# A change to a kernel

A Trainium2 kernel in Tile for eight cores. Each change is traced through the code before it is run; then its result is given, and at the end why.

## The inputs

From the reference program:

~~~python
D_MODEL = 1024
BATCH = 1
SEQ = 512
DEPTH = 2
N_MIXERS = 2
CHUNK = 64
RMS_EPS = 1e-6
RWKV_HEAD = 64
RWKV_HEADS = D_MODEL // RWKV_HEAD
DECAY_LORA = max(32, int(round(1.8 * D_MODEL ** 0.5 / 32)) * 32)
A_LORA = max(32, int(round(1.8 * D_MODEL ** 0.5 / 32)) * 32)
GATE_LORA = max(32, int(round(0.6 * D_MODEL ** 0.8 / 32)) * 32)
GN_EPS = 64e-5
N_SHIFT_MIX = 6
SGU_BLOCK = 128
D_SGU = D_MODEL
SGU_GROUPS = 8
SGU_GROUP_DIM = D_SGU // SGU_GROUPS
LN_EPS = 1e-5
D_FF = -(-8 * D_MODEL // (3 * 256)) * 256
N_A = (DEPTH + 1) // N_MIXERS + (0 if N_MIXERS == 2 else 0)
N_B = DEPTH // N_MIXERS
kernel_name = "rwkv7_sgu_interleaved_sandwich_trunk"
_drawn_inputs = setup_float32
def setup_float32(seed: int = 0) -> dict:
    key = jax.random.key(0)
    ks = jax.random.split(key, 32)
    D = D_MODEL
    nrm = lambda k, shape, scale: jax.random.normal(k, shape, jnp.float32) * scale
    return {
        "x": nrm(ks[0], (BATCH, SEQ, D), 1.0),
        "norm_gains": 1.0 + nrm(ks[1], (DEPTH, 4, D), 0.1),
        "rwkv_mix": jax.random.uniform(ks[2], (N_A, N_SHIFT_MIX, D), jnp.float32),
        "rwkv_w_rkv": nrm(ks[3], (N_A, 3, D, D), D ** -0.5),
        "rwkv_w0": jax.random.uniform(ks[4], (N_A, D), jnp.float32, -6.5, -1.5),
        "rwkv_w1": nrm(ks[5], (N_A, D, DECAY_LORA), D ** -0.5),
        "rwkv_w2": nrm(ks[6], (N_A, DECAY_LORA, D), 0.5 * DECAY_LORA ** -0.5),
        "rwkv_a0": nrm(ks[7], (N_A, D), 0.1),
        "rwkv_a1": nrm(ks[8], (N_A, D, A_LORA), D ** -0.5),
        "rwkv_a2": nrm(ks[9], (N_A, A_LORA, D), 0.5 * A_LORA ** -0.5),
        "rwkv_g1": nrm(ks[10], (N_A, D, GATE_LORA), D ** -0.5),
        "rwkv_g2": nrm(ks[11], (N_A, GATE_LORA, D), GATE_LORA ** -0.5),
        "rwkv_k_k": 0.85 + nrm(ks[12], (N_A, D), 0.05),
        "rwkv_k_a": 1.0 + nrm(ks[13], (N_A, D), 0.05),
        "rwkv_r_k": -0.04 + nrm(ks[14], (N_A, RWKV_HEADS, RWKV_HEAD), 0.02),
        "rwkv_gn_w": 1.0 + nrm(ks[15], (N_A, D), 0.1),
        "rwkv_gn_b": nrm(ks[16], (N_A, D), 0.02),
        "rwkv_w_o": nrm(ks[17], (N_A, D, D), D ** -0.5),
        "sgu_w_in": nrm(ks[18], (N_B, D, 2 * D_SGU), D ** -0.5),
        "sgu_b_in": nrm(ks[19], (N_B, 2 * D_SGU), 0.02),
        "sgu_ln_w": 1.0 + nrm(ks[20], (N_B, D_SGU), 0.1),
        "sgu_ln_b": nrm(ks[21], (N_B, D_SGU), 0.02),
        "sgu_ws": nrm(ks[22], (N_B, SGU_GROUPS, SGU_BLOCK, SGU_BLOCK), SGU_BLOCK ** -0.5),
        "sgu_bs": 1.0 + nrm(ks[23], (N_B, SGU_GROUPS, SGU_BLOCK), 0.1),
        "sgu_w_out": nrm(ks[24], (N_B, D_SGU, D), D_SGU ** -0.5),
        "ffn_w_gate": nrm(ks[25], (DEPTH, D, D_FF), D ** -0.5),
        "ffn_w_up": nrm(ks[26], (DEPTH, D, D_FF), D ** -0.5),
        "ffn_w_down": nrm(ks[27], (DEPTH, D_FF, D), D_FF ** -0.5),
    }
def setup_float32(seed=0):
    import zlib
    import numpy as np
    out = dict(_drawn_inputs(seed))
    spreads = {}
    factors = {'rwkv_w1': 3.001,
     'rwkv_w2': 2.974,
     'rwkv_gn_b': 2.967,
     'sgu_b_in': 4.129,
     'sgu_ln_b': 7.808}
    for name, (base, spread) in spreads.items():
        noise = np.random.default_rng([zlib.crc32(name.encode()), seed]).standard_normal(out[name].shape)
        drawn = base * np.exp(spread * noise) if base else spread * noise
        out[name] = __import__('jax').numpy.asarray(drawn.astype(out[name].dtype))
    for name, factor in factors.items():
        out[name] = (out[name] * factor).astype(out[name].dtype)
    return out
def setup_inputs():
    return {k: jnp.asarray(v).astype(jnp.bfloat16) for k, v in setup_float32(0).items()}
~~~

## The kernel

This version passes the check below. Parts that the changes do not touch are left out, as marked.

~~~python
import math
import ml_dtypes
import numpy as np
from concourse import mybir
import concourse.bass as bass
F32 = mybir.dt.float32
BF = mybir.dt.bfloat16
AF = mybir.ActivationFunctionType
OP = mybir.AluOpType
ALL = ("core_a", "core_b", "hbm")
GROUPS = [list(range(8))]
def input_shard_spec():
    return {
# ... lines 14 to 16 left out
        "rwkv_w2": (None, None, ALL),
        "rwkv_a0": (None, ALL),
        "rwkv_a2": (None, None, ALL),
# ... lines 20 to 33 left out
def kernel(tc, ins, outs):
    nc = tc.nc
    out = outs[0]
    V, S, PE, PL, SP = nc.vector, nc.scalar, nc.tensor, nc.gpsimd, nc.sync
    LAM = math.exp(-0.5)
    from contextlib import ExitStack
    with tc.sbuf_pool(name="sb", bufs=1) as pool, tc.psum_pool(name="ps", bufs=8) as pp, ExitStack() as es:
# ... lines 41 to 43 left out
        def sb(shape, dt=BF, name=None, tag=None):
            cnt[0] += 1
            name = name or f"t{cnt[0]}"
            return cur[0].tile(shape, dt, name=name, tag=tag or name)
        def keep(shape, dt=BF, name=None):
            return pool.tile(shape, dt, name=name)
        def ps(shape=(128, 512), dt=F32):
            cnt[0] += 1
            return pp.tile(list(shape), dt, name=f"ps{cnt[0]}", tag="ps")
        LNE, EXT, SIL, GEL = "natural_log_exp_and_others", "exp_and_others", "silu_and_others", "gelu_and_others"
        SETOF = {AF.Ln: (LNE,), AF.Exp: (LNE, EXT), AF.Tanh: (EXT,), AF.Silu: (SIL,), AF.Gelu: (GEL,)}
        tstate = {"set": None, "last": None, "pre": None}
        def nosync(a, b, why):
            tc.add_manual_dep(a.ins, b.ins.name, mybir.DependencyInfo(mybir.DependencyClass.NoSync, mybir.DependencyReason.DATA), reason=why)
        def table(name):
            p_ = S.preload_act_table_set(name)
# ... lines 60 to 62 left out
        def act(o, i, f, **kw):
            if f in SETOF and tstate["set"] not in SETOF[f]:
                table(SETOF[f][0])
            r_ = S.activation(o, i, f, **kw)
            if f in SETOF:
                nosync(r_, tstate["pre"], "table set")
                tstate["last"].append(r_)
            return r_
        sched = {mybir.EngineType.PE, mybir.EngineType.Activation, mybir.EngineType.DVE, mybir.EngineType.Pool}
        with tc.manual_schedule(engines=sched):
            ones = keep([128, 128], name="ones")
            V.memset(ones[:], 1.0)
            ident = keep([128, 128], name="ident")
            PL.affine_select(ident[:], ones[:], pattern=[[1, 128]], compare_op=OP.is_equal, fill=0.0, base=0, channel_multiplier=-1)
            x_sb = sb([64, 1024], name="x_sb")
            SP.dma_start(x_sb[:], ins["x"][0])
            rows = sb([14, 1024], name="rows")
            S.dma_start(rows[0:8, :], ins["norm_gains"].rearrange("i n d -> (i n) d"))
            SP.dma_start(rows[8:14, :], ins["rwkv_mix"][0])
            wl1 = sb([128, 8, 64], name="wl1")
            al1 = sb([128, 8, 64], name="al1")
            gl1 = sb([128, 8, 160], name="gl1")
            S.dma_start(wl1[:], ins["rwkv_w1"][0].rearrange("(p k) e -> p k e", p=128))
            table(LNE)
            SP.dma_start(al1[:], ins["rwkv_a1"][0].rearrange("(p k) e -> p k e", p=128))
            SP.dma_start(gl1[:], ins["rwkv_g1"][0].rearrange("(p k) e -> p k e", p=128))
            wr = sb([128, 24, 128], name="wr")
            def load_wr(c):
                SP.dma_start(wr[:, c * 8:c * 8 + 8, :], ins["rwkv_w_rkv"][0, c].rearrange("(p k) e -> p k e", p=128))
            load_wr(1)
            load_wr(0)
            load_wr(2)
            lvm = sb([128, 12, 64], name="lvm")
            wa2 = sb([128, 128], name="wa2")
            SP.dma_start(wa2[0:64, :], ins["rwkv_w2"][0])
            SP.dma_start(wa2[64:128, :], ins["rwkv_a2"][0])
            vrow = sb([16, 2, 128], name="vrow")
            V.memset(vrow[:], 0.0)
            for i, n in enumerate(["rwkv_w0", "rwkv_a0", "rwkv_k_k", "rwkv_k_a"]):
                SP.dma_start(vrow[i:i + 1, 0, :], ins[n][:, :])
            eps6 = keep([128, 1], F32, name="eps6")
            V.memset(eps6[:], 1e-6)
            hp = sb([128, 8, 66], name="hp")
            V.memset(hp[:, :, 0:1], 0.0)
# ... lines 107 to 114 stand in the diff
            for g in range(2):
                V.memset(ep[g][:, :, 0:1], 1.0)
            zer = keep([128, 128], name="zer")
            V.memset(zer[:], 0.0)
            blk = sb([128, 128], name="blk")
            V.memset(blk[:], 0.0)
            V.memset(blk[0:64, 0:64], 1.0)
            V.memset(blk[64:128, 64:128], 1.0)
            cen = sb([128, 128], name="cen")
            V.scalar_tensor_tensor(cen[:], blk[:], -1.0 / 64, ident[:], OP.mult, OP.add)
# ... lines 125 to 129 left out
            epsl = keep([128, 1], F32, name="epsl")
# ... lines 131 to 136 left out
            tab[:, 6, :] = np.tile(tab[0:64, 0, :].T, (2, 1))
            tab[:, 0, :] *= -0.5
            tab[:, 7, :] = -np.tile(t64[:, None] < t64[None, :], (2, 1)).astype(np.float32)
            tab[:, 8, :] = np.tile(t64[:, None] <= t64[None, :], (2, 1))
            tab[:, 9, :] = np.tile(np.eye(64), (2, 1))
            tab[:, 10, :] = 0.5 * tab[:, 7, :]
            tab[:, 11, :] = 0.5 * tab[:, 8, :]
            tabd = nc.inline_tensor(np.ascontiguousarray(tab.reshape(128, 768).astype(ml_dtypes.bfloat16)))
            SP.dma_start(lvm[:].rearrange("p a b -> p (a b)"), tabd[:])
            id64 = lvm[:, 9, :]
            g2 = sb([128, 2, 128], name="g2")
            SP.dma_start(g2[:, 0, :], ins["rwkv_g2"][0, 0:128, :])
            SP.dma_start(g2[0:32, 1, :], ins["rwkv_g2"][0, 128:160, :])
            for i, n in enumerate(["rwkv_gn_w", "rwkv_gn_b", "sgu_ln_w", "sgu_ln_b"]):
                SP.dma_start(vrow[i:i + 1, 1, :], ins[n][:, :])
            SP.dma_start(vrow[4:5, 1, :], ins["rwkv_r_k"].rearrange("o h n -> o (h n)"))
            pid_s = SP.partition_id()
            burow = keep([1, 128], name="burow")
            SP.dma_start(burow[:], ins["sgu_b_in"][:, bass.ds(pid_s * 128, 128)])
            wz = sb([128, 512], name="wz")
            PL.memset(wz[:], 0.0)
            def warm(n):
                pz_ = ps()
                for _ in range(n):
                    PE.matmul(pz_[:], lhsT=ones[:], rhs=wz[:], start=True, stop=True)
# ... lines 162 to 164 left out
            def square_of(z):
                sq = sb([128, 512])
                act(sq[:], z, AF.Square)
                return sq
            def rstd_of(sq):
                pm = ps([128, 64])
                for k in range(8):
                    PE.matmul(pm[:], lhsT=ones[:], rhs=sq[:, k * 64:(k + 1) * 64], start=(k == 0), stop=(k == 7))
                ln = sb([128, 64], F32)
                act(ln[:], pm[:], AF.Ln, bias=eps6[:], scale=1.0 / 1024)
                rs = sb([128, 64], F32)
                act(rs[:], ln[:], AF.Exp, scale=-0.5)
                return rs[:].unsqueeze(1).to_broadcast([128, 8, 64])
            def prenorm(xT, i, n):
                sq = square_of(xT[:])
                xg = sb([128, 8, 64], F32)
                V.tensor_tensor(xg[:], v3(xT[:]), gain(i, n), OP.mult)
# ... lines 182 to 185 left out
            def postnorm(z, xT, i, n):
# ... lines 187 to 193 left out
                V.tensor_tensor(xn[:], t[:].rearrange("p k t -> p (k t)"), xT[:], OP.add)
                return xn
            def gather(dst, dst_all, src, pat):
                with tc.collective(replica_groups=GROUPS, shared_outs=[dst_all], sems=1) as cc:
                    (recv,) = cc.sems
                    inc = cc.remote_dma_broadcast_einops(dst, src, remote_sem=recv, repeat=pat)
                    cc.wait_inc(recv, inc, acquire=[dst_all])
            def a2a(dst, src, pat):
                with tc.collective(replica_groups=GROUPS, shared_outs=[dst], sems=1) as cc:
                    (recv,) = cc.sems
                    inc = cc.remote_dma_broadcast_einops(dst, src, remote_sem=recv, rearrange=pat)
                    cc.wait_inc(recv, inc, acquire=[dst])
            px = [ps([128, 4, 64], BF) for _ in range(2)]
            for k in range(8):
                PE.transpose(px[k // 4][:, k % 4, :], x_sb[:, k::8], ident[0:64, 0:64])
            pc = ps([128, 8, 14], BF)
            for k in range(8):
                PE.transpose(pc[:, k, :], rows[:, k::8], ident[0:14, 0:14])
            cols = keep([128, 8, 14], F32, name="cols")
            V.tensor_copy(cols[:], pc[:])
            def gain(i, n):
                return cols[:, :, i * 4 + n].unsqueeze(2).to_broadcast([128, 8, 64])
            def colb(m, n):
                return cols[:, :, 8 + m].unsqueeze(2).to_broadcast([128, 8, n])
            mixB = {}
            def mix_col(m):
                mixB[m] = sb([128, 8, 66], name=f"mixB{m}")
                PL.tensor_copy(mixB[m][:], colb(m, 66))
# ... lines 222 to 225 left out
            PL.tensor_tensor(wlm[:], wl1[:], colb(3, 64), OP.mult)
            PL.tensor_tensor(alm[:], al1[:], colb(4, 64), OP.mult)
# ... lines 228 to 230 left out
            for f in range(2):
                act(v3(sq0[:])[:, 4 * f:4 * f + 4], px[f][:], AF.Square)
            for f in range(2):
                V.tensor_tensor(xg0[:, 4 * f:4 * f + 4], px[f][:], gain(0, 0)[:, 4 * f:4 * f + 4], OP.mult)
            rs0 = rstd_of(sq0)
            HF = (slice(0, 4), slice(4, 8))
            for f in HF:
                V.tensor_tensor(hp[:, f, 1:65], xg0[:, f], rs0[:, f], OP.mult)
# ... lines 239 to 249 stand in the diff
            dg5 = sb([128, 8, 65], name="dg5")
            for f in range(2):
                V.tensor_tensor(xs1[f][:], dh[:, HF[f], 0:65], mixB[1][:, HF[f], 0:65], OP.mult)
            for f in range(2):
                V.tensor_tensor(xs1[f][:], xs1[f][:], hp[:, HF[f], 1:66], OP.add)
            V.tensor_tensor(dg5[:], dh[:, :, 0:65], mixB[5][:, :, 0:65], OP.mult)
            pl = [ps([128, 65]) for _ in range(3)]
            for c, n, o, q, wa, wb in ((0, 64, 0, 0, wl1, wlm), (0, 64, 0, 64, al1, alm)):
# ... lines 258 to 272 stand in the diff
                    pend.append((cc.sems[i], inc, dst))
# ... lines 274 to 287 stand in the diff
            gn_w, gn_b, ln_w, ln_b, r_k = [vc[:, 1, i:i + 1] for i in range(5)]
            for f in range(2):
                V.tensor_tensor(xa1[f][:, :, 1:8, 0], xa1[f][:, :, 1:8, 0], xa1[f][:, :, 0:7, 64], OP.add)
            w0h = sb([128, 1], F32, name="w0h")
            V.tensor_scalar(w0h[:], w0, 0.5, None, OP.mult)
            a0h = sb([128, 1], F32, name="a0h")
            V.tensor_scalar(a0h[:], a0, 0.5, None, OP.mult)
            hka = sb([128, 1], F32, name="hka")
            V.tensor_scalar(hka[:], k_a, 0.5, None, OP.mult)
            kks = sb([128, 1], F32, name="kks")
            V.tensor_scalar(kks[:], k_k, 1024.0, None, OP.mult)
            oka = sb([128, 1], F32, name="oka")
            V.tensor_scalar(oka[:], k_a, -0.5, 1.0, OP.mult, OP.add)
            def m3(m):
                return m.unsqueeze(1).to_broadcast([128, 4, 64])
            HR = [slice(0, 64), slice(64, 128)]
            G2 = range(2)
            def fix(eng, t):
                eng.tensor_tensor(t[:, :, 1:8, 0], t[:, :, 1:8, 0], t[:, :, 0:7, 64], OP.add)
            def proj(c, g, t=None, ks=range(8)):
                if t is None:
                    t = ps([128, 256])
                for k in ks:
                    PE.matmul(t[:], lhsT=wr[:, c * 8 + k, :], rhs=xa[c][:, k, 4 * g:4 * g + 4, 0:64], start=(k == 0), stop=(k == 7))
                return t
            def f2(t):
                return t.rearrange("p c t -> p (c t)")
            for f in range(2):
                V.tensor_copy(v3(xT[:])[:, 4 * f:4 * f + 4], px[f][:])
            pk, kkr, ksq, rnx, prn = ([None] * 2 for _ in range(5))
            en, kk, aen, ka, kb, kp, Kt, rt, pr, pv, vt = ([None] * 2 for _ in range(11))
            BI = [sb([128, 4, 2, 64], name=f"BI{g}") for g in G2]
            Bt = [BI[g][:, :, 0, :] for g in G2]
            for g in G2:
                PL.tensor_copy(BI[g][:, :, 1, :], id64.unsqueeze(1).to_broadcast([128, 4, 64]))
            sg = [sb([128, 256], F32) for g in G2]
            ag = [sb([128, 256]) for g in G2]
            cs = [sb([128, 256], F32) for g in G2]
            s4 = [sb([128, 2, 2], F32) for g in G2]
            r4 = [sb([128, 2, 2], F32) for g in G2]
            def pairs(dst, lhs, rhs, start=True):
                for c in range(4):
# ... lines 330 to 360 stand in the diff
                V.tensor_copy(rnx[g][:], r4[g][:].unsqueeze(3).to_broadcast([128, 2, 2, 64]))
# ... lines 362 to 383 stand in the diff
                V.tensor_tensor_scan(cs[g][:], cmask[:], sg[g][:], 0.0, OP.mult, OP.add)
            X, XT, LT, pX, pXT, pLT, pL, pz, Z = ([None] * 2 for _ in range(9))
            KD, VV = ([sb([128, 4, 64], name=f"{n}{g}") for g in G2] for n in ("KD", "VV"))
            ARD = [sb([128, 4, 3, 64], name=f"ARD{g}") for g in G2]
            At, Rt, dg = ([ARD[g][:, :, i, :] for g in G2] for i in range(3))
            MQ = [sb([128, 4, 2, 64], name=f"MQ{g}") for g in G2]
            MT, QT = ([MQ[g][:, :, i, :] for g in G2] for i in range(2))
            PB = [sb([128, 4, 2, 64], name=f"PB{g}") for g in G2]
            PT, BD = ([PB[g][:, :, i, :] for g in G2] for i in range(2))
            RR = [sb([128, 4, 2, 64], name=f"RR{g}") for g in G2]
            RU, RA = ([RR[g][:, :, i, :] for g in G2] for i in range(2))
            def exps(g):
                en[g] = sb([128, 256])
                act(en[g][:], cs[g][:], AF.Exp, scale=LAM / 2)
                act(ep[g][:, :, 1:65], v3(cs[g][:]), AF.Exp, scale=-LAM / 2)
            def ab(g):
                kk[g] = sb([128, 256])
                V.tensor_tensor(kk[g][:], kkr[g][:], prn[g][:], OP.mult)
                aen[g] = sb([128, 256])
                V.scalar_tensor_tensor(aen[g][:], ag[g][:], 1.0, en[g][:], OP.add, OP.mult)
# ... lines 404 to 411 stand in the diff
                kp[g] = sb([128, 256])
                PL.tensor_tensor(kp[g][:], kb[g][:], ka[g][:], OP.mult)
                Kt[g] = sb([128, 4, 64])
                PL.tensor_tensor(f2(Kt[g][:]), kp[g][:], en[g][:], OP.mult)
            def scores(g):
                pLT[g], pL[g] = ps([128, 4, 64]), ps([128, 4, 2, 64])
                pairs(pLT[g], lambda r, c: Bt[g][r, c, :], lambda r, c: At[g][r, c, :])
                for c in range(4):
                    for r in HR:
                        PE.matmul(pL[g][r, c], lhsT=At[g][r, c, :], rhs=BI[g][r, c], start=True, stop=True)
            def init(g):
# ... lines 423 to 426 left out
                V.tensor_tensor(X[g], X[g], m3(id64), OP.add)
# ... lines 428 to 433 left out
            def load_x(g):
                pX[g], pXT[g] = ps([128, 4, 64]), ps([128, 4, 64])
                full(pX[g], ident[:], X[g], start=True)
                full(pXT[g], ident[:], m3(id64), start=True)
                full(pXT[g], ident[:], XT[g])
                XT[g] = sb([128, 4, 64], name=f"XTi_{g}")[:]
                act(XT[g], pXT[g][:], AF.Copy)
# ... lines 441 to 446 left out
            def x_up(g, li):
                pairs(pX[g], lambda r, c: XT[g][r, c, :], lambda r, c: Z[g][r, c, :], start=False)
                X[g] = sb([128, 4, 64], name=f"X{li}_{g}")[:]
                act(X[g], pX[g][:], AF.Copy)
            def xt_up(g, li):
# ... lines 452 to 454 left out
                act(XT[g], pXT[g][:], AF.Copy)
# ... lines 456 to 460 left out
            def evac(dst, lhs, rhs, mask=None, scale=None, defer=True):
                pt = ps([128, 4, 64])
                pairs(pt, lhs, rhs)
                if scale is not None:
                    act(dst, pt[:], AF.Copy, scale=scale)
# ... lines 466 to 474 left out
            def f_rk(g):
                PL.tensor_tensor(rk[g][:], rt[g][:], kp[g][:], OP.mult)
            def f_dg(g):
                PL.tensor_tensor(dg[g], ep[g][:, :, 64:65].to_broadcast([128, 4, 64]), m3(id64), OP.mult)
            def f_va(g):
                pv[g] = ps([128, 256])
                for k in range(4):
                    PE.matmul(pv[g][:], lhsT=wr[:, 16 + k, :], rhs=xa[2][:, k, 4 * g:4 * g + 4, 0:64], start=(k == 0), stop=False)
            def f_vb(g):
                for k in range(4, 8):
                    PE.matmul(pv[g][:], lhsT=wr[:, 16 + k, :], rhs=xa[2][:, k, 4 * g:4 * g + 4, 0:64], start=False, stop=(k == 7))
                vt[g] = sb([128, 4, 64])
                act(f2(vt[g][:]), pv[g][:], AF.Copy)
# ... lines 488 to 493 left out
            def f_ra(g):
                act(RA[g], pL[g][:, :, 1, :], AF.Copy, scale=-1.0)
            def f_mq(g):
                pt = wide(Kt[g], ARD[g][:, :, 0:2])
                late.append(lambda: V.tensor_tensor(MQ[g][:], pt[:], lvm[:, 7:9, :].unsqueeze(1).to_broadcast([128, 4, 2, 64]), OP.mult))
            def f_pb(g):
                pt = wide(Bt[g], ARD[g][:, :, 1:3])
                act(BD[g], pt[:, :, 1, :], AF.Copy, scale=0.5)
                late.append(lambda: V.tensor_tensor(PT[g], pt[:, :, 0, :], m3(lvm[:, 11, :]), OP.mult))
            def f_vv(g):
                evac(VV[g][:], lambda r, c: vt[g][r, c, :], lambda r, c: cen[r, r])
            def f_kd(g):
                evac(KD[g][:], lambda r, c: Kt[g][r, c, :], lambda r, c: dg[g][r, c, :], scale=1.0)
            def f_ru(g):
                evac(RU[g], lambda r, c: MT[g][r, c, :], lambda r, c: VV[g][r, c, :], scale=1.0)
# ... lines 509 to 518 stand in the diff
                PE.matmul(pb[g][:], lhsT=blkrk[:], rhs=rk[g][:], start=True, stop=True)
            def gb_of(g):
# ... lines 521 to 526 stand in the diff
                PE.transpose(vp[:], vrow[:, 1, :], ident[0:16, 0:16])
                act(vc[:, 1], vp[:], AF.Copy)
# ... lines 529 to 552 stand in the diff
            ab(1)
            scores(1)
# ... lines 555 to 569 stand in the diff
            for g in G2:
                f_rk(g)
            f_ra(0)
            pS = [None] * 2
            acc = dict(start=False, skip_group_check=True)
            def s_local(g):
                n = 4 - g
# ... lines 577 to 588 left out
                    x_up(g, li)
                xt_up(g, li)
                for f, q in fs:
                    f(q)
                if li < 5:
                    z_mm(g)
            def v_of(g):
# ... lines 596 to 608 stand in the diff
            WU = [sb([128, 4, 2, 64], name=f"WU{g}") for g in G2]
            U, W = ([WU[g][:, :, i, :] for g in G2] for i in range(2))
            ST = sb([128, 7, 64], name="ST")
            def wu(g):
                for f in range(2):
                    pt = ps([128, 2, 2, 64])
                    for c in range(2):
# ... lines 616 to 619 left out
                    else:
                        act(WU[g][:, 2:4], pt[:], AF.Copy)
# ... lines 622 to 628 left out
            def pg_add(g, f):
                fs = slice(2 * f, 2 * f + 2)
                V.tensor_tensor(PG[g][:, fs], pPG[g][:, fs], ARD[g][:, fs, 1:3], OP.add)
# ... lines 632 to 655 left out
            def norm_sq(q, f):
                n = YG[q][1]
                if f == 0:
                    ysq[q] = sb([128, n * 64])
                    act(ysq[q][:], f2(pY[q][:]), AF.Square)
                else:
                    pvar[q] = ps([128, n * 64])
                    PE.matmul(pvar[q][:], lhsT=blk[:], rhs=ysq[q][:], start=True, stop=True)
            def norm_y(q):
                c0, n = YG[q]
                yt[q] = sb([128, n * 64])
                V.tensor_tensor(yt[q][:], f2(pY[q][:]), gw[:, c0 * 64:(c0 + n) * 64], OP.mult)
            def norm_ln(q):
                n = YG[q][1]
                lnv[q] = sb([128, n * 64], F32)
                act(lnv[q][:], pvar[q][:], AF.Ln, bias=epsg[:], scale=1.0 / 64)
            def norm_ex(q):
                n = YG[q][1]
                rsv[q] = sb([128, n * 64])
                act(rsv[q][:], lnv[q][:], AF.Exp, scale=-0.5)
            def norm_b(q):
                c0, n = YG[q]
                o = slice(c0 * 64, (c0 + n) * 64)
                V.tensor_tensor(yt[q][:], yt[q][:], rsv[q][:], OP.mult)
                V.tensor_tensor(y4[:, o], yt[q][:], gb[:, o], OP.add)
            wu(0)
# ... lines 682 to 687 stand in the diff
            pg_add(0, 0)
            y_zero(0)
            y_zero(1)
            bdu(1)
            pg_mm(1)
            s_step(0)
            pg_add(0, 1)
# ... lines 695 to 734 left out
            yg = keep([128, 8, 64], name="yg")
            a2a(yg[:], y4[:], "R p (S t) -> S p R t")
        wo = keep([128, 8, 1024], name="wo")
        wov = ins["rwkv_w_o"][0].rearrange("(k p) e -> p k e", p=128)
        wout = keep([128, 8, 1024], name="wout")
        woutv = ins["sgu_w_out"][0].rearrange("(k p) e -> p k e", p=128)
        wgt, wup, wdn = [keep([128, 8, 352], name="wg0")], [keep([128, 8, 352], name="wu0")], [keep([128, 3, 1024], name="wd0")]
        wiu = keep([128, 8, 128], name="wiu")
        wiv = keep([128, 8, 128], name="wiv")
        bv = keep([1, 128], name="bv")
        ws_sb = keep([128, 128], name="ws_sb")
        bs_sb = keep([1, 128], name="bs_sb")
        lbrow = keep([1, 128], name="lbrow")
        def load_ffn(i):
            for wt, nm in ((wgt, "ffn_w_gate"), (wup, "ffn_w_up")):
                src = ins[nm][i].rearrange("(p k) e -> p k e", p=128)
                for q in range(2):
                    SP.dma_start(wt[i][:, 4 * q:4 * q + 4, :], src[:, 4 * q:4 * q + 4, :])
            d = ins["ffn_w_down"][i]
# ... lines 754 to 760 stand in the diff
            SP.dma_start(ws_sb[:], ins["sgu_ws"][0, 0])
            SP.dma_start(bs_sb[:], ins["sgu_bs"][0])
            SP.dma_start(lbrow[:], ins["sgu_ln_b"][:, :])
            SP.dma_start(bv[:], ins["sgu_b_in"][:, bass.ds(pid_s * 128 + 1024, 128)])
            wiw = ins["sgu_w_in"][0].rearrange("(p k) e -> p k e", p=128)
            SP.dma_start(wiu[:], wiw[:, :, bass.ds(pid_s * 128, 128)])
            SP.dma_start(wiv[:], wiw[:, :, bass.ds(pid_s * 128 + 1024, 128)])
            for q in range(4):
                SP.dma_start(wout[:, 2 * q:2 * q + 2, :], woutv[:, 2 * q:2 * q + 2, :])
        phase.close()
        cur[0] = es.enter_context(tc.sbuf_pool(name="phB", bufs=1, reuse_waits="tile"))
        wgt.append(sb([128, 8, 352], name="wg1"))
        wup.append(sb([128, 8, 352], name="wu1"))
        wdn.append(sb([128, 3, 1024], name="wd1"))
        wz2 = sb([128, 512], name="wz2")
        def warm(n):
            p_ = ps()
            for _ in range(n):
                PE.matmul(p_[:], lhsT=ones[:], rhs=wz2[:], start=True, stop=True)
        def bc(ap, n=4):
            return ap.unsqueeze(1).to_broadcast([128, n, 64])
        def halves(t):
            return [t[:, 0:4], t[:, 4:8]]
        def prep(xT, i, n, i2, n2):
            gg = sb([128, 8], F32, tag="gg")
            V.tensor_tensor(gg[:], cols[:, :, i * 4 + n], cols[:, :, i2 * 4 + n2], OP.mult)
            gq = sb([128, 8], F32, tag="gq")
            V.tensor_tensor(gq[:], cols[:, :, i * 4 + n], cols[:, :, i * 4 + n], OP.mult)
            G2 = sb([128, 8, 128], tag="G2")
            PL.tensor_copy(G2[:], gq[:].unsqueeze(2).to_broadcast([128, 8, 128]))
            sqx = sb([128, 512], tag="sqx")
            act(sqx[:], xT[:], AF.Square)
            xgp = sb([128, 8, 64], F32, tag="xgp")
            V.tensor_tensor(xgp[:], v3(xT[:]), gain(i, n), OP.mult)
            xg2 = sb([128, 8, 64], F32, tag="xg2")
            V.tensor_tensor(xg2[:], v3(xT[:]), gain(i2, n2), OP.mult)
            sx = sb([128, 64], F32, tag="sx")
            return gg, G2, xgp, xg2, sx, sqx
        def prep_sum(P):
            pm = ps([128, 64])
            for k in range(8):
                PE.matmul(pm[:], lhsT=ones[:], rhs=P[5][:, k * 64:(k + 1) * 64], start=(k == 0), stop=(k == 7))
            V.tensor_copy(P[4][:], pm[:])
        def rsqrt_of(s, square=False):
            ln = sb([128, 64], F32)
            act(ln[:], s[:], AF.Ln, bias=eps6[:], scale=1.0 / 1024)
            rs = sb([128, 64], F32)
            act(rs[:], ln[:], AF.Exp, scale=-0.5)
# ... lines 809 to 811 left out
            act(rq[:], ln[:], AF.Exp, scale=-1.0)
            return rs, rq
        KP = ((0, 2), (2, 2), (4, 4))
        def residual_h(z, P):
            gg, G2, xgp, xg2, sx, _ = P
            sq, zx, zq = sb([128, 8, 64], tag="sq"), sb([128, 8, 64], tag="zx"), sb([128, 8, 64], F32, tag="zq")
            pa, pb, pc_ = ps([128, 64]), ps([128, 64]), ps([128, 64])
            for f in range(2):
                act(halves(sq)[f], z[f][:], AF.Square)
                V.tensor_tensor(halves(zx)[f], z[f][:], halves(xgp)[f], OP.mult)
                V.tensor_tensor(halves(zq)[f], z[f][:], gg[:, 4 * f:4 * f + 4].unsqueeze(2).to_broadcast([128, 4, 64]), OP.mult)
            for f in range(2):
                for k in range(4 * f, 4 * f + 4):
                    PE.matmul(pa[:], lhsT=ones[:], rhs=sq[:, k, :], start=(k == 0), stop=(k == 7))
            for f in range(2):
                for k in range(4 * f, 4 * f + 4):
                    PE.matmul(pb[:], lhsT=G2[:, k, :], rhs=sq[:, k, :], start=(k == 0), stop=(k == 7))
                for k in range(4 * f, 4 * f + 4):
                    PE.matmul(pc_[:], lhsT=ones[:], rhs=zx[:, k, :], start=(k == 0), stop=(k == 7))
# ... lines 831 to 834 left out
            V.tensor_tensor(s1[:], s1[:], sx[:], OP.add)
            V.tensor_tensor(s2[:], s1[:], s2[:], OP.add)
            V.tensor_scalar(s2[:], s2[:], 0.0, None, OP.max)
            rs2 = rsqrt_of(s2)
            for f, eng in ((1, PL), (0, V)):
                eng.tensor_tensor(halves(zq)[f], halves(zq)[f], bc(rs[:]), OP.mult)
                eng.tensor_tensor(halves(zq)[f], halves(zq)[f], halves(xg2)[f], OP.add)
# ... lines 842 to 845 left out
        def residual_x(z, rs, xT, i, n):
# ... lines 847 to 849 left out
            PL.tensor_tensor(t[:], t[:], bc(rs[:], 8), OP.mult)
            xn = sb([128, 512], F32, tag=f"xn{(i * 2 + n // 2) % 2}")
            PL.tensor_tensor(xn[:], t[:].rearrange("p k t -> p (k t)"), xT[:], OP.add)
            return xn
        def gather2(h, nm):
            hx = [sb([128, nk, 512], name=f"{nm}{q}", tag=f"{nm[:2]}{q}") for q, (_, nk) in enumerate(KP)]
            with tc.collective(replica_groups=GROUPS, shared_outs=[t[:] for t in hx], sems=len(KP)) as cc:
                inc = [cc.remote_dma_broadcast_einops(hx[q][:], h[q][:], remote_sem=cc.sems[q], repeat="R p k t -> S p k (R t)")
                       for q in range(len(KP))]
                for q in range(len(KP)):
                    cc.wait_inc(cc.sems[q], inc[q], acquire=[hx[q][:]])
# ... lines 861 to 904 left out
        def ffn_down(i, acts):
# ... lines 906 to 908 left out
            with tc.collective(replica_groups=GROUPS, shared_outs=[t[:] for t in rec], sems=3) as cc:
# ... lines 910 to 918 left out
                for q, (d0, nd) in enumerate(PIECES):
                    for d in range(d0, d0 + nd):
# ... lines 921 to 927 left out
                        else:
                            act(part[q][:, d - d0, :], pd[d][:], AF.Copy)
                    inc.append(cc.remote_dma_broadcast_einops(rec[q][:], part[q][:], remote_sem=cc.sems[q], rearrange="R p d (S t) -> S p R d t"))
                for q in range(3):
                    cc.wait_inc(cc.sems[q], inc[q], acquire=[rec[q][:]])
            z = [ps([128, 4, 64]) for _ in range(2)]
            for q, (d0, nd) in enumerate(PIECES):
                for r in range(8):
                    PE.matmul(z[d0 // 4][:, d0 % 4:d0 % 4 + nd, :], lhsT=ident[:], rhs=rec[q][:, r], start=(r == 0), stop=(r == 7))
            return z
        with tc.manual_schedule(engines=sched):
            V.memset(wz2[:], 0.0)
            P = prep(xT, 0, 1, 0, 2)
            prep_sum(P)
            warm(2)
            z = out_proj(wo, yg)
# ... lines 944 to 946 left out
            xT = residual_x(z, rs, xT, 0, 1)
            for t in (wgt[1], wup[1]):
                for q in (0, 4):
                    PL.tensor_copy(t[0:1, q, 0:1], h[0][0:1, 0, 0:1])
            for q in (0, 2):
                PL.tensor_copy(wdn[1][0:1, q, 0:1], h[0][0:1, 0, 0:1])
            load_ffn(1)
            warm(13)
            P = prep(xT, 0, 3, 1, 0)
# ... lines 956 to 959 left out
            def sgu_consts(m):
                if m == 0:
                    p = ps([128, 1], BF)
                    PE.transpose(p[:], burow[:], ident[0:1, 0:1])
                    V.tensor_copy(bu[:], p[:])
                    p = ps([128, 128], BF)
                    PE.transpose(p[:], ws_sb[:], ident[:])
                    V.tensor_copy(wsT[:], p[:])
                    V.memset(wsT[64:128, 0:64], 0.0)
                elif m == 1:
                    p = ps([1, 128])
                    PE.matmul(p[:], lhsT=ones[:, 0:1], rhs=wsT[:], start=True, stop=True)
                    V.tensor_copy(rsrow[:], p[:])
                else:
                    p = ps([128, 128])
                    PE.matmul(p[:], lhsT=lbrow[:], rhs=rsrow[:], start=True, stop=False)
                    PE.matmul(p[:], lhsT=ones[0:1, :], rhs=bs_sb[:], start=False, stop=True)
# ... lines 977 to 982 left out
            xT = residual_x(z, rs, xT, 0, 3)
            warm(9)
            P = prep(xT, 1, 1, 1, 2)
# ... lines 986 to 989 left out
            for t in range(4):
                PE.matmul(pvt[t][:], lhsT=ones[0:1, :], rhs=bv[:], start=True, stop=False)
# ... lines 992 to 999 left out
            act(ug[:], pu_[:], AF.Gelu, bias=bu[:])
# ... lines 1001 to 1006 left out
            gather(stg[:], stg[:], st[:].rearrange("p a t -> p (a t)"), "R p e -> S p R e")
            sm = sb([128, 8], F32)
            V.tensor_reduce(sm[:], stg[:].rearrange("p r e -> p e r"), mybir.AxisListType.X, OP.add)
# ... lines 1010 to 1015 left out
            act(var[:], var[:], AF.Ln, bias=epsl[:])
# ... lines 1017 to 1036 left out
            xT = residual_x(z, rs, xT, 1, 1)
# ... lines 1038 to 1062 left out
            with tc.collective(replica_groups=GROUPS, shared_outs=[t[:] for t in og], sems=2) as cc:
                inc = [cc.remote_dma_broadcast_einops(og[q][:], xo[q][:], remote_sem=cc.sems[q], repeat="R p f -> S p R f") for q in range(2)]
                for q in range(2):
                    cc.wait_inc(cc.sems[q], inc[q], acquire=[og[q][:]])
# ... lines 1067 to 1069 left out
~~~

## The check

Each version is built for the chip and then run in the instruction-level simulator with its race detector on. The run must end, and the outputs must be finite and agree with the reference within bounds. A version can fail by a data race, a semaphore race, a deadlock, NaN or inf, wrong values, a read of memory that it has not written, or a refusal by the build. The simulator fills memory that was never written with NaN and refuses most reads of bytes that still belong to an earlier tile. Tile gives a tile its slot at its first write; tiles of one tag take their slots in the order in which the code first writes them, while other ready work may be reordered; a deadlock over slots is found when the kernel is built.

## Change 1, to the kernel above

~~~diff
--- before.py
+++ after.py
@@ -107,8 +107,9 @@
             V.memset(hp[:, :, 65:66], 0.0)
             dh = sb([128, 8, 66], name="dh")
             V.memset(dh[:, :, 65:66], 0.0)
-            lh = sb([128, 3, 65], name="lh")
-            V.memset(lh[:, 2, :], 0.0)
+            lh = sb([128, 65], name="lh")
+            lp = sb([128, 2, 65], name="lp")
+            V.memset(lp[:, 1, :], 0.0)
             mhalf = sb([128, 4], F32, name="mhalf")
             V.memset(mhalf[:], -0.5)
             ep = [sb([128, 4, 66], name=f"ep{g}") for g in range(2)]
@@ -239,11 +240,13 @@
             table(EXT)
             for f in HF:
                 V.tensor_tensor(dh[:, f, 0:65], hp[:, f, 0:65], hp[:, f, 1:66], OP.subtract)
+            xT = keep([128, 512], F32, name="xT0")
             xs = {m: sb([128, 8, 65], name=f"xs{m}") for m in (0, 2)}
             xa = {m: sb([128, 8, 8, 65], name=f"xa{m}") for m in (0, 2)}
             xs1 = [sb([128, 4, 65], name=f"xs1_{f}") for f in range(2)]
             xa1 = [sb([128, 4, 8, 65], name=f"xa1_{f}") for f in range(2)]
-            lg = sb([128, 3, 8, 65], name="lg")
+            lg = sb([128, 8, 65], name="lg")
+            lq = sb([128, 2, 8, 65], name="lq")
             def xs_of(eng, m):
                 eng.tensor_tensor(xs[m][:], dh[:, :, 0:65], mixB[m][:, :, 0:65], OP.mult)
                 eng.tensor_tensor(xs[m][:], xs[m][:], hp[:, :, 1:66], OP.add)
@@ -258,15 +261,15 @@
                 for wt, src in ((wa, hp[:, :, 1:66]), (wb, dh[:, :, 0:65])):
                     for k in range(8):
                         PE.matmul(pl[c][q:q + n, :], lhsT=wt[:, k, o:o + n], rhs=src[:, k], start=(k == 0 and wt is wa), stop=(k == 7 and wt is wb))
+            vp = ps([128, 16], BF)
+            PE.transpose(vp[:], vrow[:, 0, :], ident[0:16, 0:16])
+            vc = keep([128, 2, 16], F32, name="vc")
             for c, n, o in ((2, 32, 128), (1, 128, 0)):
                 for f, src in enumerate((hp[:, :, 1:66], dg5[:])):
                     for k in range(8):
                         PE.matmul(pl[c][0:n, :], lhsT=gl1[:, k, o:o + n], rhs=src[:, k], start=(k == 0 and f == 0), stop=(k == 7 and f == 1))
-            vp = ps([128, 16], BF)
-            PE.transpose(vp[:], vrow[:, 0, :], ident[0:16, 0:16])
-            vc = keep([128, 2, 16], F32, name="vc")
             xs_of(V, 0)
-            with tc.collective(replica_groups=GROUPS, shared_outs=[xa1[0][:], xa1[1][:], lg[:], xa[0][:], xa[2][:]], sems=5) as cc:
+            with tc.collective(replica_groups=GROUPS, shared_outs=[xa1[0][:], xa1[1][:], lg[:], xa[0][:], lq[:], xa[2][:]], sems=6) as cc:
                 pend = []
                 def send(dst, src, i, pat):
                     inc = cc.remote_dma_broadcast_einops(dst, src, remote_sem=cc.sems[i], repeat=pat)
@@ -274,14 +277,14 @@
                 for f in range(2):
                     send(xa1[f][:], xs1[f][:], f, "R p k t -> S p k R t")
                 xs_of(V, 2)
-                xT = keep([128, 512], F32, name="xT0")
-                act(lh[:, 0, :], pl[0][:], AF.Copy)
-                act(lh[0:32, 2, :], pl[2][0:32, :], AF.Copy)
-                act(lh[:, 1, :], pl[1][:], AF.Copy)
-                send(lg[:], lh[:], 2, "R p c t -> S p c R t")
+                act(lh[:], pl[0][:], AF.Copy)
+                send(lg[:], lh[:], 2, "R p t -> S p R t")
                 act(vc[:, 0], vp[:], AF.Copy)
+                act(lp[0:32, 1, :], pl[2][0:32, :], AF.Copy)
+                act(lp[:, 0, :], pl[1][:], AF.Copy)
                 send(xa[0][:], xs[0][:], 3, "R p k t -> S p k R t")
-                send(xa[2][:], xs[2][:], 4, "R p k t -> S p k R t")
+                send(lq[:], lp[:], 4, "R p c t -> S p c R t")
+                send(xa[2][:], xs[2][:], 5, "R p k t -> S p k R t")
                 for s_, inc, dst in pend:
                     cc.wait_inc(s_, inc, acquire=[dst])
             w0, a0, k_k, k_a = [vc[:, 0, i:i + 1] for i in range(4)]
@@ -330,31 +333,38 @@
                     for r in HR:
                         PE.matmul(dst[r, c, :], lhsT=lhs(r, c), rhs=rhs(r, c), start=start, stop=True, skip_group_check=not start)
             pk[0], pk[1] = ps([128, 256]), ps([128, 256])
-            for f, g in ((0, 0), (0, 1), (1, 0), (1, 1)):
+            for f, g in ((0, 0), (1, 0), (0, 1), (1, 1)):
                 for k in range(4):
                     PE.matmul(pk[g][:], lhsT=wr[:, 8 + 4 * f + k, :], rhs=xa1[f][:, k, 4 * g:4 * g + 4, 0:64], start=(f + k == 0), stop=(f == 1 and k == 3))
-            fix(V, lg)
-            lw_ = sb([64, 8, 64], name="lw_")
-            act(lw_[:], lg[0:64, 0, :, 0:64], AF.Tanh)
+            V.tensor_tensor(lg[:, 1:8, 0], lg[:, 1:8, 0], lg[:, 0:7, 64], OP.add)
+            lw_ = [sb([64, 4, 64], name=f"lw_{g}") for g in G2]
+            pwa = [None] * 2
             gh = sb([128, 2, 8, 64], name="gh")
+            def lw_of(g):
+                act(lw_[g][:], lg[0:64, 4 * g:4 * g + 4, 0:64], AF.Tanh)
+            def pwa_of(g):
+                pwa[g] = ps([128, 2, 256])
+                PE.matmul(pwa[g][:, 0], lhsT=wa2[0:64, :], rhs=lw_[g][:], start=True, stop=True)
+                PE.matmul(pwa[g][:, 1], lhsT=wa2[64:128, :], rhs=lg[64:128, 4 * g:4 * g + 4, 0:64], start=True, stop=True)
             def th_w(g):
-                act(sg[g][:], pw_[:, g * 256:g * 256 + 256], AF.Tanh, bias=w0h[:], scale=0.5)
+                act(sg[g][:], pwa[g][:, 0], AF.Tanh, bias=w0h[:], scale=0.5)
             def th_a(g):
-                act(ag[g][:], pa_[:, g * 256:g * 256 + 256], AF.Tanh, bias=a0h[:], scale=0.5)
+                act(ag[g][:], pwa[g][:, 1], AF.Tanh, bias=a0h[:], scale=0.5)
+            def kb_of(g):
+                kb[g] = sb([128, 256])
+                act(kb[g][:], pk[g][:], AF.Copy)
             def kkr_of(g):
                 kkr[g] = sb([128, 256])
+                V.tensor_scalar(kkr[g][:], kb[g][:], kks[:], None, OP.mult)
                 ksq[g] = sb([128, 256])
-                if g == 0:
-                    V.tensor_scalar(kkr[g][:], pk[g][:], kks[:], None, OP.mult)
-                    V.tensor_tensor(ksq[g][:], kkr[g][:], kkr[g][:], OP.mult)
-                else:
-                    act(kkr[g][:], pk[g][:], AF.Copy, scale=kks[:])
-                    act(ksq[g][:], pk[g][:], AF.Square, scale=kks[:])
+                V.tensor_tensor(ksq[g][:], kkr[g][:], kkr[g][:], OP.mult)
+            pq = [None] * 2
             def ssq(g):
-                pq = ps([128, 2, 2])
+                pq[g] = ps([128, 2, 2])
                 for j in range(2):
-                    PE.matmul(pq[:, j, :], lhsT=ksq[g][:, j * 128:j * 128 + 128], rhs=blk[:, 0::64], start=True, stop=True)
-                V.tensor_scalar(s4[g][:], pq[:], 1e-24 * 2.0 ** 20, None, OP.max)
+                    PE.matmul(pq[g][:, j, :], lhsT=ksq[g][:, j * 128:j * 128 + 128], rhs=blk[:, 0::64], start=True, stop=True)
+            def inv_root(g):
+                V.tensor_scalar(s4[g][:], pq[g][:], 1e-24 * 2.0 ** 20, None, OP.max)
                 PL.tensor_tensor(r4[g][:], s4[g][:], mhalf[:].rearrange("p (a b) -> p a b", b=2), OP.pow)
             def spread(g):
                 rnx[g] = sb([128, 2, 2, 64])
@@ -362,22 +372,6 @@
                 prn[g] = ps([128, 256])
                 for j in range(2):
                     PE.matmul(prn[g][:, j * 128:j * 128 + 128], lhsT=rnx[g][:, j].rearrange("p a b -> p (a b)"), rhs=ident[:], start=True, stop=True)
-            kkr_of(0)
-            pw_, pa_ = ps(), ps()
-            PE.matmul(pw_[:], lhsT=wa2[0:64, :], rhs=lw_[:], start=True, stop=True)
-            PE.matmul(pa_[:], lhsT=wa2[64:128, :], rhs=lg[64:128, 0, :, 0:64], start=True, stop=True)
-            ssq(0)
-            th_w(0)
-            th_a(0)
-            kkr_of(1)
-            ssq(1)
-            th_w(1)
-            act(gh[:, 0], lg[:, 1, :, 0:64], AF.Tanh, scale=0.5)
-            pgg = ps()
-            pg = [pgg[:, 0:256], pgg[:, 256:512]]
-            ob = ones[:, 0:64].unsqueeze(1).to_broadcast([128, 8, 64])
-            PE.matmul(pgg[:], lhsT=g2[:, 0, :], rhs=ob, start=True, stop=False)
-            PE.matmul(pgg[:], lhsT=g2[0:32, 1, :], rhs=ob[0:32], start=False, stop=False)
             def decay_a(g):
                 V.tensor_scalar(sg[g][:], sg[g][:], 1.0, None, OP.add)
             def decay_b(g):
@@ -404,8 +398,6 @@
                 V.tensor_tensor(Bt[g], v3(kk[g][:]), v3(aen[g][:]), OP.mult)
                 V.tensor_tensor(At[g], v3(kk[g][:]), ep[g][:, :, 0:64], OP.mult)
             def kcopy(g):
-                kb[g] = sb([128, 256])
-                act(kb[g][:], pk[g][:], AF.Copy)
                 ka[g] = sb([128, 256])
                 act(ka[g][:], ag[g][:], AF.Identity, scale=hka[:], bias=oka[:])
             def k_of(g):
@@ -509,10 +501,9 @@
             gg = sb([128, 512])
             gb = sb([128, 512])
             gw = sb([128, 512])
-            def f_gg(g):
-                o = slice(g * 256, g * 256 + 256)
-                act(gg[:, o], pg[g], AF.Copy, scale=0.5)
-                act(gw[:, o], pg[g], AF.Copy, scale=gnh[:])
+            def f_gg():
+                act(gg[:], pg[0][:], AF.Copy, scale=0.5)
+                act(gw[:], pg[0][:], AF.Copy, scale=gnh[:])
             pb = [None] * 2
             def gb_mm(g):
                 pb[g] = ps([128, 256])
@@ -521,6 +512,8 @@
                 o = slice(g * 256, g * 256 + 256)
                 V.tensor_tensor(gb[:, o], pb[g][:], f2(vt[g][:]), OP.mult)
                 PL.tensor_scalar(gb[:, o], gb[:, o], gn_b, None, OP.add)
+            def gb_gate(g):
+                o = slice(g * 256, g * 256 + 256)
                 PL.tensor_tensor(gb[:, o], gb[:, o], gg[:, o], OP.mult)
             def late_cols():
                 vp = ps([128, 16], BF)
@@ -529,24 +522,36 @@
             gnh = sb([128, 1], F32, name="gnh")
             blkrk = sb([128, 128], name="blkrk")
             rk = [sb([128, 256]) for g in G2]
+            lw_of(0)
+            kb_of(0)
+            lw_of(1)
+            kkr_of(0)
+            pwa_of(0)
+            ssq(0)
+            pwa_of(1)
+            th_w(0)
+            th_a(0)
+            inv_root(0)
             decay_a(0)
             decay_b(0)
+            kb_of(1)
+            kkr_of(1)
+            ssq(1)
+            th_w(1)
             exps(0)
+            inv_root(1)
+            decay_a(1)
             spread(0)
+            ab(0)
+            decay_b(1)
             fix(V, xa[0])
-            decay_a(1)
-            decay_b(1)
+            pr[0] = ps([128, 256])
+            proj(0, 0, pr[0], range(4))
+            scores(0)
             exps(1)
             th_a(1)
-            act(gh[0:32, 1], lg[0:32, 2, :, 0:64], AF.Tanh, scale=0.5)
-            pr[0] = proj(0, 0)
-            ab(0)
-            scores(0)
             spread(1)
-            pr[1] = proj(0, 1)
-            late_cols()
-            PE.matmul(pgg[:], lhsT=g2[:, 0, :], rhs=f2(gh[:, 0]), start=False, stop=False)
-            PE.matmul(pgg[:], lhsT=g2[0:32, 1, :], rhs=f2(gh[0:32, 1]), start=False, stop=True)
+            proj(0, 0, pr[0], range(4, 8))
             init(0)
             z_mm(0)
             load_x(0)
@@ -555,15 +560,13 @@
             rt[0] = sb([128, 256])
             act(rt[0][:], pr[0][:], AF.Copy)
             kcopy(0)
+            kcopy(1)
+            f_ra(0)
+            pr[1] = proj(0, 1)
             rt[1] = sb([128, 256])
             act(rt[1][:], pr[1][:], AF.Copy)
-            kcopy(1)
-            V.tensor_scalar(gnh[:], gn_w, 0.5, None, OP.mult)
-            V.tensor_scalar(blkrk[:], blk[:], r_k, None, OP.mult)
-            f_ra(0)
-            f_gg(0)
-            f_gg(1)
-            fix(V, xa[2])
+            fix(V, lq)
+            ob = ones[:, 0:64].unsqueeze(1).to_broadcast([128, 8, 64])
             for g in G2:
                 k_of(g)
                 f_dg(g)
@@ -596,13 +599,28 @@
                 pv[g] = proj(2, g)
                 vt[g] = sb([128, 4, 64])
                 act(f2(vt[g][:]), pv[g][:], AF.Copy)
+            act(gh[:, 0], lq[:, 0, :, 0:64], AF.Tanh, scale=0.5)
+            act(gh[0:32, 1], lq[0:32, 1, :, 0:64], AF.Tanh, scale=0.5)
+            pg = [None] * 2
+            def gate_mm(j):
+                if j == 0:
+                    pg[0] = ps()
+                    PE.matmul(pg[0][:], lhsT=g2[:, 0, :], rhs=ob, start=True, stop=False)
+                    PE.matmul(pg[0][:], lhsT=g2[0:32, 1, :], rhs=ob[0:32], start=False, stop=False)
+                else:
+                    PE.matmul(pg[0][:], lhsT=g2[:, 0, :], rhs=f2(gh[:, 0]), start=False, stop=False)
+                    PE.matmul(pg[0][:], lhsT=g2[0:32, 1, :], rhs=f2(gh[0:32, 1]), start=False, stop=True)
             half(0, [(v_of, 0)])
             init(1)
             z_mm(1)
             load_x(1)
+            late_cols()
+            V.tensor_scalar(gnh[:], gn_w, 0.5, None, OP.mult)
+            V.tensor_scalar(blkrk[:], blk[:], r_k, None, OP.mult)
+            fix(V, xa[2])
             half(1, [(f_ra, 1), (f_mq, 0), (v_of, 1)])
             for i, fs in enumerate([[(f_kd, 0), (f_vv, 0)], [(f_kd, 1), (f_mq, 1)], [(f_pb, 0)], [(f_ru, 0), (f_vv, 1)], [(f_pb, 1), (gb_mm, 0), (gb_of, 0)],
-                                    [(f_ru, 1), (gb_mm, 1), (gb_of, 1), (s_local, 0)], [], []]):
+                                    [(f_ru, 1), (gb_mm, 1), (gb_of, 1), (s_local, 0)], [(gate_mm, 0)], [(gate_mm, 1)]]):
                 half(i + 2, fs)
             PG = [sb([128, 4, 2, 64], name=f"PG{g}") for g in G2]
             GT, PhT = ([PG[g][:, :, i, :] for g in G2] for i in range(2))
@@ -682,6 +700,9 @@
             s_local(1)
             wu(1)
             table(LNE)
+            f_gg()
+            gb_gate(0)
+            gb_gate(1)
             bdu(0)
             pg_mm(0)
             st_copy(0)
@@ -754,7 +775,7 @@
             SP.dma_start(wdn[i][:, 0:2, :], d[0:256, :].rearrange("(k p) e -> p k e", p=128))
             SP.dma_start(wdn[i][0:96, 2, :], d[256:352, :])
         with tc.manual_schedule(engines={mybir.EngineType.SP}):
-            PL.tensor_copy(wo[0:1, 0, 0:1], lg[0:1, 0, 0, 0:1])
+            PL.tensor_copy(wo[0:1, 0, 0:1], lg[0:1, 0, 0:1])
             for q in range(4):
                 SP.dma_start(wo[:, 2 * q:2 * q + 2, :], wov[:, 2 * q:2 * q + 2, :])
             load_ffn(0)
~~~

### Trace

1. Hunks in order.
- `lh` [128,3,65] becomes `lh` [128,65] and `lp` [128,2,65]; the zero fill moves to `lp[:, 1, :]`.
- `xT` is created earlier; `lg` [128,3,8,65] becomes `lg` [128,8,65] and `lq` [128,2,8,65].
- The transpose into `vp` moves ahead of the `gl1` matmuls; the collective goes from 5 to 6 semaphores, and a sixth send is added.
- `pk` loop order changes. `lw_` is split per g. `pw_, pa_` (two banks) become one tile `pwa[g]`. `kb`, `kkr`, `ssq` and `inv_root` are rearranged.
- `pgg` goes; `pg[0]` is filled in `gate_mm`, and `f_gg`/`gb_gate` run after `table(LNE)`.
- `fix(V, xa[2])` moves from before `k_of` to after `half(0, ...)`; `fix(V, lq)` is new.
- The `wo` trigger copy is reindexed for the new `lg`.

2. Are `lh` and `lp` written before they are sent? `act(lh[:], pl[0][:])` fills all 128 × 65. In `lp`, plane 0 comes from `pl[1]`, plane 1 from the zero fill, with rows 0:32 from `pl[2]`. Every byte is written before `send(lq[:], lp[:], 4, ...)`. This closes.

3. Do the semaphores match? Indices are f=0 and 1 for `xa1`, 2 for `lg`, 3 for `xa[0]`, 4 for `lq`, 5 for `xa[2]`: six distinct, `sems=6`. `pend` holds six entries, and each wait names its own semaphore and destination. `shared_outs` lists `lq`. Closed by `cc.wait_inc(s_, inc, acquire=[dst])`.

4. Does the earlier `vp` starve PSUM slots? First writes go `pl[0]`, `vp`, `pl[2]`, `pl[1]`, beside `px[0]` and `px[1]`: six. `pk[0]` and `pk[1]` make eight. `act` frees `pl` and `vp`; the `xT` copies free `px`. `pwa[0]` then waits only on readers that come earlier on their engines. No cycle shows.

5. The `pk` order is (0,0), (1,0), (0,1), (1,1) as (f,g). For `pk[0]`, the start is at f=0, k=0 and the stop at f=1, k=3; `pk[1]` is the same. Each group is whole in its bank. Closes.

6. `pwa[g] = ps([128, 2, 256])` holds 2 × 256 × 4 = 2048 bytes, exactly one bank. Do the two start flags destroy anything? The first matmul fills columns 0:256 and ends; the second clears the bits, not the data, and fills 256:512. Neither accumulates later, so the flags are harmless.

7. Do those two writes overlap in time? The lines are:
`PE.matmul(pwa[g][:, 0], lhsT=wa2[0:64, :], rhs=lw_[g][:], ...)`
`PE.matmul(pwa[g][:, 1], lhsT=wa2[64:128, :], rhs=lg[64:128, ...], ...)`
The first contracts over partitions 0:64, the second over 64:128. They are different row tiles of the same 64-row mode, with outputs on all 128 partitions, so all four quadrants of the same bank. The Trainium skill's PSUM page says different row tiles may not access one PSUM bank at the same time, that software must synchronise them, and that this raises the collision error in one bank and quadrant at four or more fp32 columns. Here there are 256.

8. Does anything separate them? They are adjacent on TensorE. The first waits for the `Tanh` into `lw_[g]`; the second needs `lg` after the `V.tensor_tensor(lg[:, 1:8, 0], ...)` add, on which that `Tanh` already depends. So the second is ready when the first starts. The Trainium skill's TensorE page has matmuls on disjoint row groups starting about 4 ns apart; program order sets the order of starts and ends but does not prevent overlap. Tile gives two TensorE instructions queue order only, which is not enough across row tiles. The removed code used `pw_, pa_ = ps(), ps()`, two banks. Finding: a bank conflict, for g=0 and again for g=1.

9. Does `pairs` share this shape? Its rows 0:64 write `dst[0:64]` and rows 64:128 write `dst[64:128]`, which are different quadrants, so that use is no counterexample. In `gate_mm`, K=128 and K=32 share rows 0:32, so they are not disjoint row tiles.

10. `inv_root` chain: `kb` is written by ScalarE, `kkr` and `ksq` by VectorE, and `pq[g]` by TensorE before `inv_root(g)` reads it. `spread(g)` follows each `inv_root(g)`. `kcopy` no longer makes `kb`, but `kb_of` runs for both g before `k_of`. Closes.

11. Is `xa[2]` complete when it is first read? `half(0, [(v_of, 0)])` runs `for f, q in fs: f(q)`, and `v_of` does `pv[g] = proj(2, g)`, reading `xa[2][:, k, 0:4, 0:64]`. `fix(V, xa[2])` now comes only after `late_cols()`. In code order the read precedes the add, so Tile orders the add after the read. Chunks 1, 2 and 3 at column 0 lack the column 64 of chunks 0, 1 and 2, the previous token's mixed part. `v_of(1)` in `half(1, ...)` reads the corrected tile. So tokens 64, 128 and 192 get wrong v, and the state carries it on. This is a second finding, of finite wrong values; the lines left out of `half` are not shown to repair it.

12. The gate: `gate_mm(0)` opens with ones, and `gate_mm(1)` adds the tanh parts in the same bank; `gh` and `lq` are ready, since `fix(V, lq)` precedes both `Tanh` calls. `f_gg` follows both. `gnh` is written after `late_cols()`. `gb_gate` follows `f_gg` and `gb_of`. Closes.

13. Slot pressure in the halves: at `gate_mm(0)` the tiles still open are about `pXT` for both g, one `pz`, `pS[0]` and `pg[0]`, five of eight. The removed `pgg` was held over a longer stretch. No deadlock follows from printed lines.

14. Ranking. The row-tile writes into `pwa[0]` come first, while the kernel runs, on every schedule that keeps the PE order. The unfixed `xa[2]` read comes later and would show only in the final comparison, as wrong values. The forecast is a PSUM bank conflict at `pwa_of(0)`; wrong values are the outcome if the checker does not count row tiles of one engine as concurrent.

Verdict before the run: it fails with a data race (chance of passing: 7 in 100).

### Result

The version failed with a data race.

~~~text
concourse.bass_interp.WorkerRaceCondition: Worker process crashed during simulation: 1 (exit code 1), 2 (exit code 1), 3 (exit code 1), 4 (exit code 1), 5 (exit code 1), 7 (exit code 1), 8 (exit code 1)
Worker 1 raised bass_rust.PsumBankConflict: PSUM bank conflict (core 0): PE WRITE(ps97_430) and the earlier PE WRITE(ps97_430) both use PSUM bank 4, partitions 0-31, and nothing orders them: the earlier instruction is PE instruction #218 and engine PE is only synchronized with PE instructions through #184. PSUM collision: two Tensor Engine matmuls from different row tiles (stationary operands at SBUF partitions 0 and 64, tiling mode 64x128) write the same PSUM bank quadrant (partitions 0-127 and 0-127) without ordering. The PE array runs different row tiles of one tiling mode concurrently; on  [cut]
Prior Instruction I-431 :  PE Matmult wait:S[Activation_88]>=9 out=[dt.float32@ps97_430_set:[[512, 128], [1, 256]]] in=[dt.bfloat16@lw_0_400_set:[[256, 64], [1, 256]], dt.bfloat16@wa2_126_set:[[128, 64], [1, 128]]] start_tensor_calc=True stop_tensor_calc=True tile_size=(64, 128) tile_position=(0, 0) ldweights=False  update:S[PE_88]++1 layer=timed_kernel
Current Instruction I-432 :  PE Matmult wait:S[DMAHOSTGEN3_88]>=16 out=[dt.float32@ps97_430_set+256:[[512, 128], [1, 256]]] in=[dt.bfloat16@lg_252_set+33280:[[520, 64], [65, 4], [1, 64]], dt.bfloat16@wa2_126_set+8192:[[128, 64], [1, 128]]] start_tensor_calc=True stop_tensor_calc=True tile_size=(64, 128) tile_position=(64, 0) ldweights=False  update:S[PE_88]++1 layer=timed_kernel
Prior Instruction Traceback:
File "kernel.py", line 529, in kernel
pwa_of(0)
File "kernel.py", line 347, in pwa_of
PE.matmul(pwa[g][:, 0], lhsT=wa2[0:64, :], rhs=lw_[g][:], start=True, stop=True)
~~~

## Trying a fix

Steps 7 and 8 found this: I-431 and I-432 are the `pwa_of(0)` matmuls, both in `ps97_430`, bank 4, at tile positions (0, 0) and (64, 0). Separate tiles repair both g. Step 11's late `fix(V, xa[2])` is mended too. The message is cut.

~~~diff
--- before.py
+++ after.py
@@ -344,11 +344,11 @@
                 act(lw_[g][:], lg[0:64, 4 * g:4 * g + 4, 0:64], AF.Tanh)
             def pwa_of(g):
-                pwa[g] = ps([128, 2, 256])
-                PE.matmul(pwa[g][:, 0], lhsT=wa2[0:64, :], rhs=lw_[g][:], start=True, stop=True)
-                PE.matmul(pwa[g][:, 1], lhsT=wa2[64:128, :], rhs=lg[64:128, 4 * g:4 * g + 4, 0:64], start=True, stop=True)
+                pwa[g] = [ps([128, 256]), ps([128, 256])]
+                PE.matmul(pwa[g][0][:], lhsT=wa2[0:64, :], rhs=lw_[g][:], start=True, stop=True)
+                PE.matmul(pwa[g][1][:], lhsT=wa2[64:128, :], rhs=lg[64:128, 4 * g:4 * g + 4, 0:64], start=True, stop=True)
             def th_w(g):
-                act(sg[g][:], pwa[g][:, 0], AF.Tanh, bias=w0h[:], scale=0.5)
+                act(sg[g][:], pwa[g][0][:], AF.Tanh, bias=w0h[:], scale=0.5)
             def th_a(g):
-                act(ag[g][:], pwa[g][:, 1], AF.Tanh, bias=a0h[:], scale=0.5)
+                act(ag[g][:], pwa[g][1][:], AF.Tanh, bias=a0h[:], scale=0.5)
             def kb_of(g):
                 kb[g] = sb([128, 256])
@@ -611,4 +611,5 @@
                     PE.matmul(pg[0][:], lhsT=g2[:, 0, :], rhs=f2(gh[:, 0]), start=False, stop=False)
                     PE.matmul(pg[0][:], lhsT=g2[0:32, 1, :], rhs=f2(gh[0:32, 1]), start=False, stop=True)
+            fix(V, xa[2])
             half(0, [(v_of, 0)])
             init(1)
@@ -618,5 +619,4 @@
             V.tensor_scalar(gnh[:], gn_w, 0.5, None, OP.mult)
             V.tensor_scalar(blkrk[:], blk[:], r_k, None, OP.mult)
-            fix(V, xa[2])
             half(1, [(f_ra, 1), (f_mq, 0), (v_of, 1)])
             for i, fs in enumerate([[(f_kd, 0), (f_vv, 0)], [(f_kd, 1), (f_mq, 1)], [(f_pb, 0)], [(f_ru, 0), (f_vv, 1)], [(f_pb, 1), (gb_mm, 0), (gb_of, 0)],
~~~

The two row tiles now write different banks, and both `v_of` calls read the repaired `xa[2]`. The new risk is slots: when `pwa_of(1)` is issued, `pk[1]`, four `pwa` tiles and `pq[0]` make six of eight. SBUF use is unchanged. What remains is a later fault in the rearranged halves or the gate that the first stop hid. Chance of passing: 85 in 100.

The patched version passed the check.

The pass confirms that nothing else in the changed kernel fails the check; the patched version was not run on a chip. The patch cures the pair fault by giving each row tile its own bank. It gives up the single-bank `pwa[g]`, so each g takes two slots of eight, and keeps the split by g. The moved `fix(V, xa[2])` was not run alone, so its need rests on the code.

## Why change 1 failed

The rule that decides the case is on the Trainium skill's PSUM page: different row tiles may not write one bank quadrant at once. Disjoint columns do not help, and TensorE queue order does not prevent the overlap.

Before the change, `pw_, pa_ = ps(), ps()` gave each row tile its own bank.

A chip can meet this fault too: error 1004 was measured on trn2 for such pairs at four or more fp32 columns per matmul, and here there are 256.

The trace in hindsight. The forecast was right. Steps 6 to 8 decided it, and the message confirms the pair, the bank sharing and the two row tiles.

Step 8 does not establish its sentence "So the second is ready when the first starts". The second also needs `wa2[64:128]`, which the step leaves out, and I-432 carries a wait `DMAHOSTGEN3_88>=16`; whether that wait was already met when I-431 started is not printed. It does not order I-432 after I-431, so the finding stands.

Step 13 rested partly on left-out lines. The failing version was built and reached the simulation, and the patched version keeps the same `gate_mm` placement and passes, which settles the slot doubt for both.

Step 11's second fault, `v_of(0)` ahead of `fix(V, xa[2])`, follows from the code but was not run to its effect. The patched version lacks it: the add now stands ahead of `half(0, [(v_of, 0)])`.

To carry over. When two matmuls of one tiling mode with stationary operands at different start partitions (here 0 and 64) are merged into one PSUM tile, check that no bank quadrant receives both unless something stronger than TensorE queue order separates them.
